# Moving eight gate tiles of blocks 2 and 3 from the interleaved gate units into the paired seven-product projection phase

A Trainium2 kernel in raw Bass, reviewed for correctness before it was run.

## The reference

~~~python
import math
import jax, jax.numpy as jnp
from jax import lax
import numpy as np
D_MODEL = 1024
BATCH = 1
SEQ = 2048
DEPTH = 1
CHUNK = 64
Q_BLOCK = 128
ATT_HEADS = 4
ATT_HEAD_DIM = 64
ATT_V_DIM = 2 * ATT_HEAD_DIM
ATT_QK_WIDTH = 2 * ATT_HEADS * ATT_HEAD_DIM
ATT_WIDTH = ATT_HEADS * ATT_V_DIM
CONV_WIDTH = D_MODEL // 2
CONV_K = 3
ROPE_THETA = 500000.0
ROPE_DIM = ATT_HEAD_DIM // 4
NORM_EPS = 1e-6
SUBLN_EPS = 1e-5
N_BRANCH = 2
SPLIT_SIZES = (ATT_QK_WIDTH, ATT_QK_WIDTH, ATT_WIDTH, ATT_WIDTH,
               CONV_WIDTH, CONV_WIDTH, CONV_WIDTH, CONV_WIDTH,
               D_MODEL, D_MODEL)
IN_WIDTH = sum(SPLIT_SIZES)
kernel_name = "hybrid_diffattn_shortconv_gated_block"
def rmsnorm(x, w, eps):
    xf = x.astype(jnp.float32)
    xf = xf * lax.rsqrt(jnp.mean(xf * xf, axis=-1, keepdims=True) + eps)
    return (xf * w.astype(jnp.float32)).astype(x.dtype)
def partial_rotary(t, positions):
    half = ROPE_DIM // 2
    freqs = ROPE_THETA ** (-jnp.arange(0, ROPE_DIM, 2, dtype=jnp.float32) / ROPE_DIM)
    ang = positions.astype(jnp.float32)[..., None] * freqs
    cos = jnp.cos(ang)[:, :, None, :].astype(t.dtype)
    sin = jnp.sin(ang)[:, :, None, :].astype(t.dtype)
    t1, t2, rest = t[..., :half], t[..., half:ROPE_DIM], t[..., ROPE_DIM:]
    return jnp.concatenate([t1 * cos - t2 * sin, t2 * cos + t1 * sin, rest], axis=-1)
def diff_attention(q, k, v, positions, lam):
    b, s = q.shape[0], q.shape[1]
    nb = s // Q_BLOCK
    scale = 1.0 / math.sqrt(ATT_HEAD_DIM)
    k_chunk = positions // CHUNK
    q_blocks = jnp.moveaxis(q.reshape(b, nb, Q_BLOCK, 2 * ATT_HEADS, ATT_HEAD_DIM), 1, 0)
    p_blocks = jnp.moveaxis(positions.reshape(b, nb, Q_BLOCK), 1, 0)
    def one_block(args):
        qb, pb = args
        sc = jnp.einsum('bqhd,bkhd->bhqk', qb, k,
                        preferred_element_type=jnp.float32) * scale
        mask = k_chunk[:, None, None, :] <= (pb // CHUNK)[:, None, :, None]
        sc = jnp.where(mask, sc, jnp.finfo(jnp.float32).min)
        pr = jax.nn.softmax(sc, axis=-1).reshape(b, ATT_HEADS, 2, Q_BLOCK, s)
        a = pr[:, :, 0] - lam * pr[:, :, 1]
        return jnp.einsum('bhqk,bkhe->bqhe', a.astype(v.dtype), v)
    out = lax.map(one_block, (q_blocks, p_blocks))
    return jnp.moveaxis(out, 0, 1).reshape(b, s, ATT_HEADS, ATT_V_DIM)
def short_conv(u, w):
    return lax.conv_general_dilated(u, w.astype(u.dtype), window_strides=(1,),
                                    padding=[(CONV_K - 1, 0)],
                                    dimension_numbers=('NWC', 'WIO', 'NWC'),
                                    feature_group_count=CONV_WIDTH)
def setup_inputs(seed: int = 0) -> dict:
    key = jax.random.key(seed)
    ks = jax.random.split(key, 16)
    f32 = jnp.float32
    x = jax.random.normal(ks[0], (BATCH, SEQ, D_MODEL), f32)
    positions = jnp.broadcast_to(jnp.arange(SEQ, dtype=jnp.int32)[None, :], (BATCH, SEQ))
    pre_norm_w = 1.0 + 0.02 * jax.random.normal(ks[1], (DEPTH, D_MODEL), f32)
    w_in = jax.random.normal(ks[2], (DEPTH, D_MODEL, IN_WIDTH), f32) * D_MODEL ** -0.5
    merge_bias = 0.01 * jax.random.normal(ks[3], (DEPTH, N_BRANCH, D_MODEL), f32)
    lambda_q1 = 0.1 * jax.random.normal(ks[4], (DEPTH, ATT_HEAD_DIM), f32)
    lambda_k1 = 0.1 * jax.random.normal(ks[5], (DEPTH, ATT_HEAD_DIM), f32)
    lambda_q2 = 0.1 * jax.random.normal(ks[6], (DEPTH, ATT_HEAD_DIM), f32)
    lambda_k2 = 0.1 * jax.random.normal(ks[7], (DEPTH, ATT_HEAD_DIM), f32)
    subln_w = 1.0 + 0.02 * jax.random.normal(ks[8], (DEPTH, ATT_V_DIM), f32)
    w_att_out = jax.random.normal(ks[9], (DEPTH, ATT_WIDTH, D_MODEL), f32) * ATT_WIDTH ** -0.5
    conv_w = jax.random.normal(ks[10], (DEPTH, CONV_K, 1, CONV_WIDTH), f32) * CONV_K ** -0.5
    w_conv_out = jax.random.normal(ks[11], (DEPTH, CONV_WIDTH, D_MODEL), f32) * CONV_WIDTH ** -0.5
    w_out = jax.random.normal(ks[12], (DEPTH, D_MODEL, D_MODEL), f32) * D_MODEL ** -0.5
    post_norm_w = 1.0 + 0.02 * jax.random.normal(ks[13], (DEPTH, D_MODEL), f32)
    return {"x": x, "positions": positions, "pre_norm_w": pre_norm_w, "w_in": w_in,
            "merge_bias": merge_bias, "lambda_q1": lambda_q1, "lambda_k1": lambda_k1,
            "lambda_q2": lambda_q2, "lambda_k2": lambda_k2, "subln_w": subln_w,
            "w_att_out": w_att_out, "conv_w": conv_w, "w_conv_out": w_conv_out,
            "w_out": w_out, "post_norm_w": post_norm_w}
def reference(x, positions, pre_norm_w, w_in, merge_bias, lambda_q1, lambda_k1,
              lambda_q2, lambda_k2, subln_w, w_att_out, conv_w, w_conv_out,
              w_out, post_norm_w):
    b, s, _ = x.shape
    split_idx = list(np.cumsum(SPLIT_SIZES)[:-1])
    for layer in range(DEPTH):
        lambda_init = 0.8 - 0.6 * math.exp(-0.3 * layer)
        h = rmsnorm(x, pre_norm_w[layer], NORM_EPS)
        proj = h @ w_in[layer]
        (q, k, v, z_att, gb, gc, u, z_conv, g_att, g_conv) = jnp.split(proj, split_idx, axis=-1)
        q = partial_rotary(q.reshape(b, s, 2 * ATT_HEADS, ATT_HEAD_DIM), positions)
        k = partial_rotary(k.reshape(b, s, 2 * ATT_HEADS, ATT_HEAD_DIM), positions)
        v = v.reshape(b, s, ATT_HEADS, ATT_V_DIM)
        lam = (jnp.exp(jnp.sum(lambda_q1[layer].astype(jnp.float32) * lambda_k1[layer].astype(jnp.float32)))
               - jnp.exp(jnp.sum(lambda_q2[layer].astype(jnp.float32) * lambda_k2[layer].astype(jnp.float32)))
               + lambda_init)
        att = diff_attention(q, k, v, positions, lam)
        att = rmsnorm(att, subln_w[layer], SUBLN_EPS) * (1.0 - lambda_init)
        att = att.reshape(b, s, ATT_WIDTH) * jax.nn.silu(z_att)
        y_att = att @ w_att_out[layer]
        cv = gb * short_conv(gc * u, conv_w[layer])
        y_conv = (cv * jax.nn.silu(z_conv)) @ w_conv_out[layer]
        m = (jax.nn.sigmoid(g_att + merge_bias[layer, 0]) * y_att
             + jax.nn.sigmoid(g_conv + merge_bias[layer, 1]) * y_conv)
        x = x + rmsnorm(m @ w_out[layer], post_norm_w[layer], NORM_EPS)
    return x
_drawn_inputs = setup_inputs
def setup_inputs(seed=0):
    import zlib
    import numpy as np
    out = dict(_drawn_inputs(seed))
    spreads = {}
    factors = {'merge_bias': 8.0,
     'lambda_k1': 3.875,
     'lambda_q2': 4.14,
     'subln_w': 5.938,
     'post_norm_w': 3.885}
    for name, (base, spread) in spreads.items():
        noise = np.random.default_rng([zlib.crc32(name.encode()), seed]).standard_normal(out[name].shape)
        drawn = base * np.exp(spread * noise) if base else spread * noise
        out[name] = __import__('jax').numpy.asarray(drawn.astype(out[name].dtype))
    for name, factor in factors.items():
        out[name] = (out[name] * factor).astype(out[name].dtype)
    return out
~~~

## The kernel before

This version passed the check below.

Parts that the change does not touch are left out, as marked.

~~~python
from contextlib import ExitStack
import numpy as np
import concourse.bass as bass
import concourse.mybir as mybir
from concourse.alu_op_type import AluOpType as ALU
ACT = mybir.ActivationFunctionType
F32 = mybir.dt.float32
F32R = mybir.dt.float32r
I32 = mybir.dt.int32
AX_X = mybir.AxisListType.X
P = 128
D = 1024
S = 2048
KT = D // P
CHUNK_SHIFT = 6
VH = 4
SH = 2 * VH
HD = 64
VD = 128
WIDTH = 512
ROPE = HD // 4
HALF = ROPE // 2
REST = HD - ROPE
THETA = 500000.0
EPS = 1e-6
SUB_EPS = 1e-5
LAMBDA_INIT = 0.8 - 0.6
SCALE = HD ** -0.5
MASKED = -1e30
LOWEST = -3e38
BLK = 512
NB = S // BLK
NT = S // P
QPB = BLK // P
QK_TILES = 8
Z_TILES = 4
CONV_TILES = 16
GATE_TILES = 16
N_TILES = QK_TILES + Z_TILES + CONV_TILES + GATE_TILES
Z0 = QK_TILES
C0 = Z0 + Z_TILES
G0 = C0 + CONV_TILES
LINE = QK_TILES + Z_TILES + CONV_TILES
CONV_P = Z_TILES
QK_P = CONV_P + CONV_TILES
PIECES = GATE_TILES + KT
QK_ORDER = (0, 1, 4, 5, 2, 3, 6, 7)
LINE_PAIRS = LINE // 2
PAIR_ORDER = (0, 1, 2, 3, 10, 4, 5, 11, 6, 7, 8, 9, 12, 13)
ONE_PAIR = ("P1", "P5", "P6", "P7", "P2", "P4", "P3")
FIRST_TWO = ("P1", "P2", "P5", "P6", "P7", "P4", "P3")
LAST_TWO = ("P1", "P5", "P6", "P7", "P4", "P2", "P3")
X, Y = LINE_PAIRS - 2, LINE_PAIRS - 1
PRODUCTS = ([(q, x) for x in FIRST_TWO for q in (0, 1)] + [(q, x) for q in range(2, X) for x in ONE_PAIR]
            + [(q, x) for x in LAST_TWO for q in (X, Y)])
POS = {qx: i for i, qx in enumerate(PRODUCTS)}
S_SUMS = ("S1", "S2", "S3", "S4")
S_POS = {qx: i for i, qx in enumerate(
    [(q, x) for x in S_SUMS for q in (0, 1)] + [(q, x) for q in range(2, X) for x in S_SUMS]
    + [(q, x) for x in S_SUMS for q in (X, Y)])}
SUM_POS = {qx: i for i, qx in enumerate(
# ... lines 62 to 64 left out
A_SLOTS = 6
# ... lines 66 to 73 left out
SEQ = ([(p, b) for p in range(LINE) for b in (0, 1)]
       + [(tile(q, x), b) for x, b in ((0, 2), (1, 3), (1, 2), (0, 3)) for q in (0, 1)]
       + [(tile(q, x), b) for q in range(2, X) for x, b in ((0, 2), (1, 2), (0, 3), (1, 3))]
       + [(tile(q, x), b) for x, b in ((1, 3), (1, 2), (0, 2), (0, 3)) for q in (X, Y)])
AT = {pb: i for i, pb in enumerate(SEQ)}
H_ORDER = (2, 0, 1, 3)
FIRST_PAIR_P = QK_P + 4
SLOTS = 14
TURN = (6.28125, 0.00193500518798828125, 3.01991693e-07)
ROUND = 1.5 * 2 ** 23
PI_BELOW = 3.1415925
TILES = VH * NT
PAIRS = TILES // 2
QB = 2 * P
UNITS = GATE_TILES * NB
PER_UNIT = 3 * KT
LEAD = 2 * PER_UNIT
K_IN, V_IN, Q_IN = 2 * 16, 16, 4 * 16
RING = 5
WO_ORDER = (4, 5, 7, 0, 1, 2, 3, 6)
WO_AT = ((0, 1), (2, 3), (4,), (5,), (6,), (7,), (), ())
WO_KEPT = 3
USES = 2 * KT + 2 * QPB
def tile_of(p):
    return p + Z0 if p < QK_P else QK_ORDER[p - QK_P]
def kind_of(p):
    return "z" if p < CONV_P else "conv" if p < QK_P else "qk"
def place_of(p):
    return p if p < CONV_P else (p - CONV_P) % 4 if p < QK_P else tile_of(p) % 4
def stores_of(p):
    if kind_of(p) == "conv":
        return 1 if place_of(p) == 3 else 0
    if kind_of(p) == "qk":
        return 4 if place_of(p) == 0 else len(segments(place_of(p)))
    return 1
def segments(j):
    at, out = (j - 1) * P, []
    while at < j * P:
        to = min(j * P, (at // REST + 1) * REST)
        out.append((at - (j - 1) * P, to - (j - 1) * P, at // REST * HD + ROPE + at % REST))
        at = to
    return out
def stage_at(p, b):
    return (AT[p - 1 if kind_of(p) == "conv" and place_of(p) == 3 else p, b] + 2) % 4
def stored_to(p, i):
    last = max(AT[x, y] for x, y in SEQ if QK_P <= x < p)
    return NT // 4 + sum(stores_of(x) for x, y in SEQ[:last + 1] if stage_at(x, y) == i)
def stored_before(p, b):
    return NT // 4 + sum(stores_of(x) for x, y in SEQ[:AT[p, b]] if stage_at(x, y) == stage_at(p, b))
def stored_in_all(i):
    return NT // 4 + sum(stores_of(x) for x, y in SEQ if stage_at(x, y) == i)
def done_at(p, b):
    return NT + AT[p, b] + 1
def nth(p, b, kind, places):
    return sum(kind_of(x) == kind and (kind == "z" or place_of(x) in places) for x, _ in SEQ[:AT[p, b] + 1])
def nth_sigmoid(p, b):
# ... lines 130 to 144 left out
class Plan:
# ... lines 146 to 168 left out
    def keys(self, G):
        return P * (self.tile(G)[1] + 1) if self.causal else S
# ... lines 171 to 221 left out
def build(nc, t):
    with ExitStack() as whole:
        def sem(name):
            return whole.enter_context(nc.semaphore(name))
        def held(name, shape, dt=F32, ctx=whole):
            return ctx.enter_context(nc.sbuf_tensor(name, shape, dt))
        def scratch(name, shape):
            return nc.dram_tensor(name, shape, F32, kind="Internal").ap()
        bank = [whole.enter_context(nc.psum_tensor(f"bank{i}", [P, 512], F32)) for i in range(8)]
# ... lines 231 to 453 left out
        block = whole.enter_context(nc.Block())
        def by_plan(eng, attend):
            eng.wait_ge(flag_ready, 1)
            causal = eng.value_load(causal_flag[0:1, 0:1], min_val=0, max_val=1)
            with eng.If(causal == 1):
# ... lines 459 to 463 left out
        def columns(i):
            return i // QPB, slice(i % QPB * P, (i % QPB + 1) * P)
        def h_slot(bb, k):
            i = (KT * bb + k) % SLOTS
            return ht[H_ORDER[0]][:, i] if i < KT else hx[i - KT][:]
        def unit_weights(u):
            return first_w[u] if u < 2 else w[u % 2]
        def pieces_at(p):
            q = 2 * (p - CONV_P - 2)
            return (q, q + 1) if 0 <= q < PIECES else (None, None)
        def formed(eng, p, b):
            q, side = PAIR_ORDER.index(p // 2), p % 2
            if b < 2:
                eng.wait_ge(proj_done, AT[p, b] + 1)
            elif (side, b) == (0, 2):
                eng.wait_ge(proj_done, product_at(POS[q, "P2"]))
            elif (side, b) == (1, 3):
                eng.wait_ge(sum_done, SUM_POS[q, "C22"] + 1)
            elif (side, b) == (1, 2):
                eng.wait_ge(sum_done, SUM_POS[q, "C21"] + 1)
            else:
                eng.wait_ge(sum_done, SUM_POS[q, "C12"] + 1)
        raw_pair = (raw, raw_late)
        def half_of(tile, h):
            return tile[:, h * 512:h * 512 + 512].rearrange("p (k c) -> p k c", c=P)
        def a_source(i):
            q, x = PRODUCTS[i]
            if x in ("P1", "P2", "P4"):
                return half_of(raw_pair[q % 2][x == "P4"], 0 if x == "P1" else 1)
            return (s_3 if x == "P7" else s_124)[q % 2][:].rearrange("p (k c) -> p k c", c=P)
        def a_slot(i):
            return a_op[i % A_SLOTS]
        def t_place(x, k):
            return ht[(x - 1) // 2][:, (x - 1) % 2 * 4 + k]
        def t_source(x, k):
            return {1: t_14, 2: t_2, 3: t_3, 4: t_14}[x][k][:]
        def store_rest(eng, p, b):
            st = stage_at(p, b)
            eng.wait_ge(dve_done, done_at(p, b))
            for lo, hi, row in segments(place_of(p)):
                eng.dma_start(qk_s[tile_of(p) // 4, :, row:row + hi - lo, b * BLK:(b + 1) * BLK]
                              .rearrange("s p e -> p s e"), stage[st][lo:hi]).then_inc(stored[st], 16)
        T_SUMS, T_ORDER = (3, 1, 2, 4), (1, 2, 3, 4)
        def wa_group(m):
            return 0 if m < 3 else 1 if m == 3 else m // 2
        def ring_at(n, i):
            return (n * USES + i) % RING
        def ring_count(n, i):
            return (n * USES + i) // RING + 1
        def rows_before(n, i):
            return sum(x % USES >= 2 * KT for x in range((n * USES + i) % RING, n * USES + i, RING))
        @block.sync
        def _(sp):
            def load_x(i):
# ... lines 518 to 544 left out
            for i in range(NT):
                if i + 7 < NT:
                    load_x(i + 7)
                sp.wait_ge(dve_done, i + 1)
                sp.dma_start(v_s[:, :, i].rearrange("h p s e -> p h s e"), by_heads(i)).then_inc(stored[i % 4], 16)
            sp.wait_ge(v_done, NT)
            sp.dma_start(cos_z[:].bitcast(I32), t["positions"].to_broadcast([P, S])).then_inc(pos_in, 16)
# ... lines 552 to 571 left out
            def store_piece(q):
                sp.wait_ge(piece_lo_done, q + 1)
                sp.dma_start(split_s[q], piece[q % 2][:].bitcast(F32)).then_inc(piece_stored[q % 2], 16)
            def load_half_pair(q, x):
                if q == 0:
                    sp.wait_ge(w_lo_done, LINE - 2 + x + 5)
                    sp.wait_ge(w_hi_done, LINE - 2 + x + 5)
                elif q == 1:
                    sp.wait_ge(ht_stored, 16 * 2 * (NB - 1))
                    sp.wait_ge(t_sum, 8)
                else:
# ... lines 583 to 586 left out
            def load_tables(half):
                cs = slice(half * S // 2, (half + 1) * S // 2)
                sp.dma_start(cos_t[:], rope_s[0, :, cs]).then_inc(table_in, 16)
                sp.dma_start(sin_t[:], rope_s[1, :, cs]).then_inc(table_in, 16)
            def before_tile(p):
                if 4 <= p + 2 < LINE:
# ... lines 593 to 609 left out
                    load_piece(1)
                if p == QK_P - 1:
                    load_tables(0)
            def store_block(p, b):
                kind, j = kind_of(p), place_of(p)
                st = stage_at(p, b)
                cs = slice(b * BLK, (b + 1) * BLK)
                if kind == "conv" and j != 3:
                    return
                sp.wait_ge(dve_done, done_at(p, b))
                if kind == "z":
                    sp.dma_start(z_s[p * P:(p + 1) * P, cs], stage[st][:, 0, :]).then_inc(stored[st], 16)
                elif kind == "conv":
                    c0 = (p - CONV_P) // 4 * P
                    sp.dma_start(cv_s[:, c0:c0 + P, cs].rearrange("s p e -> p s e"), stage[st][:]
                                 ).then_inc(stored[st], 16)
                elif j:
                    for lo, hi, row in segments(j):
                        sp.dma_start(qk_s[tile_of(p) // 4, :, row:row + hi - lo, cs].rearrange("s p e -> p s e"),
                                     stage[st][lo:hi]).then_inc(stored[st], 16)
                else:
                    for half in range(2):
                        rows = qk_s[tile_of(p) // 4, half, :, cs].rearrange("(h r) n -> h r n", r=HD)
                        for a in range(2):
                            sp.dma_start(rows[:, a * HALF:(a + 1) * HALF, :], stage[st][a * HD:(a + 1) * HD, half, :]
                                         ).then_inc(stored[st], 16)
            for p in range(LINE):
                qa, qb = pieces_at(p)
# ... lines 638 to 657 left out
            def load_q(plan, B):
                pair, ti = plan.tile(2 * B)
                qs = slice(ti // 2 * QB, ti // 2 * QB + QB)
                for half in range(2):
                    for at in (0, HD):
                        sp.dma_start(q_st[B % 2][at:at + HD, half].bitcast(F32),
                                     qk_s[0, half, pair * P:(pair + 1) * P, qs].rearrange("(h j) n -> j h n", h=2)
                                     ).then_inc(q_loaded[B % 2], 16)
            def load_unit(u, half=None):
                if u >= 4:
                    if half:
                        sp.wait_ge(unit_done, u - 1)
                    else:
                        sp.wait_ge(unit_half, u - 1)
                for x in range(2) if half is None else (half,):
                    sp.dma_start(unit_weights(u)[:, :, 4 * x:4 * x + 4].bitcast(F32),
                                 split_s[u % GATE_TILES].rearrange("p s (k c) -> p s k c", k=KT)[:, :, 4 * x:4 * x + 4]
                                 ).then_inc(first_in[u] if u < 2 else unit_w[2 * (u % 2) + x], 16)
            for q in (0, 1):
                store_block(tile(q, 0), 2)
            for q in (2, 3):
                for x in range(2):
                    load_half_pair(q, x)
            for b, x in ((3, 1), (2, 1)):
                for q in (0, 1):
                    store_block(tile(q, x), b)
            for x in range(2):
                load_half_pair(4, x)
            for q in (0, 1):
# ... lines 687 to 708 left out
            load_unit(0)
            load_unit(1)
            for c in range(BLK, S, BLK):
                load_k(Plan(True), 0, c)
            sp.wait_ge(proj_done, product_at(POS[X, "P2"] - 1))
            load_unit(2)
            load_v(Plan(True), 0, 0)
            sp.wait_ge(proj_done, product_at(POS[X, "P3"] - 1))
            load_unit(3)
            for c in range(BLK, S, BLK):
                load_v(Plan(True), 0, c)
            def store_gate(u):
                g, bb = u % GATE_TILES, u // GATE_TILES
                sp.wait_ge(gate_out, u + 1)
                c0 = H_ORDER[bb] * BLK
                sp.dma_start(gate_s[g * P:(g + 1) * P, c0:c0 + BLK], gate_st[u % 2][:]
                             ).then_inc(gate_stored[u % 2], 16)
            def load_h(bb, k):
                sp.dma_start(h_slot(bb, k).bitcast(F32), ht_s[bb - 1][:, k]).then_inc(ht_in[k // 2], 16)
            def store_att(plan, B):
                pair, ti = plan.tile(2 * B)
                sp.wait_ge(o_lo_done, B + 1)
                sp.dma_start(att_s[:, pair * VD:(pair + 1) * VD, ti // 2 * QB:ti // 2 * QB + QB]
                             .rearrange("s p e -> p s e"), o_st[B % 2][:]).then_inc(att_stored[B % 2], 16)
            def load_branch(n, k):
                b = NB - 1 - n
                src = (att_s, cv_s)[k // 4]
                sp.dma_start(br[k][:].bitcast(F32),
                             src[:, k % 4 * P:(k % 4 + 1) * P, b * BLK:(b + 1) * BLK].rearrange("s p n -> p s n")
                             ).then_inc(br_in[k // 4], 16)
            def load_wa(m):
                sp.dma_start(wa[m][:].bitcast(F32), split_s[GATE_TILES + m].rearrange("p s (k c) -> p s k c", k=KT)
                             ).then_inc(wa_in[wa_group(m)], 16)
# ... lines 742 to 755 left out
                    else:
                        sp.wait_ge(m_lo_done, was_n * KT + was // 2 + 1)
                if i < 2 * KT:
                    r0 = (i % 2) * D + (i // 2) * P
                    src = gate_s[r0:r0 + P, b * BLK:(b + 1) * BLK]
                else:
                    r0 = b * BLK + (i - 2 * KT) // 2 * P
                    src = t["x"][r0:r0 + P, (i % 2) * 512:(i % 2) * 512 + 512]
                sp.dma_start(ring[place][:], src).then_inc(ring_loaded[place], 16)
            def gates(part):
                for x in range(part[0], part[1]):
                    u, i = divmod(x, PER_UNIT)
                    bb, g = divmod(u, GATE_TILES)
                    if g == GATE_TILES - 1 and i == 5 and bb < NB - 1:
                        sp.wait_ge(ht_free, bb + 1)
                        for k in (6, 7):
                            load_h(bb + 1, k)
                    if i == PER_UNIT // 2 - 1 and 4 <= u + 2 < UNITS:
                        load_unit(u + 2, 0)
                    if i == PER_UNIT - 1:
                        if 4 <= u + 2 < UNITS:
                            load_unit(u + 2, 1)
                        if u >= 1:
                            store_gate(u - 1)
                        if u == 1:
                            for x, s_ in enumerate(stored):
                                sp.wait_ge(s_, 16 * stored_in_all(x))
                        if g % 2 == 1 and g < 12 and bb < NB - 1:
                            load_h(bb + 1, g // 2)
                        if bb == NB - 1 and g in (1, 3, 5):
                            load_wa(g // 2)
            def attend(plan):
                gates((0, LEAD))
                for R in plan.rounds:
                    G = R + 1
                    pair = G // NT
                    if G % 2 == 0 and 2 <= G < TILES - 2:
                        sp.wait_ge(qk_done, 2 * plan.before(G))
                        load_q(plan, G // 2 + 1)
                    if R >= 5 and R % 2 == 1 and R <= TILES + 3:
                        store_att(plan, (R - 5) // 2)
                    if R % 2 == 0 and 2 <= R <= TILES:
                        B = R // 2 - 1
                        if B >= 2:
                            sp.wait_ge(o_gated, B - 1)
                        pr, ti = plan.tile(2 * B)
                        sp.dma_start(z_in[B % 2][:], z_s[pr * VD:(pr + 1) * VD, ti // 2 * QB:ti // 2 * QB + QB]
                                     ).then_inc(z_loaded[B % 2], 16)
                    if R % 2 == 1 and 3 <= R <= TILES + 1:
                        B = (R - 3) // 2
# ... lines 806 to 840 left out
                for s_ in gate_stored:
                    sp.wait_ge(s_, 16 * (UNITS - 6) // 2)
                for i in range(2):
                    ring_load(0, i)
# ... lines 845 to 852 left out
                ring_load(0, 4)
                sp.wait_ge(unit_done, UNITS)
                load_wa(4)
                for s_ in att_stored:
# ... lines 857 to 866 left out
            for s_ in gate_stored:
                sp.wait_ge(s_, 16 * UNITS // 2)
            for i in range(RING, 2 * KT):
                ring_load(0, i)
# ... lines 871 to 891 left out
            for place, s_ in enumerate(y_stored):
                sp.wait_ge(s_, 16 * rows_before(NB, (place - NB * USES) % RING))
        @block.gpsimd
        def _(pool):
# ... lines 896 to 901 left out
            pool.wait_ge(ht_lo_done, 2 * NT)
            pool.wait_ge(dve_done, done_at(QK_P - 1, 1))
            for s_ in piece_stored:
                pool.wait_ge(s_, 16 * PIECES // 2)
# ... lines 906 to 927 left out
            for k in range(4):
                t_sums(3, k)
            pool.wait_ge(dve_done, done_at(QK_P + 2, 1))
            for k in range(4):
                t_sums(1, k)
# ... lines 933 to 967 left out
            for x in S_SUMS:
                for q in (X, Y):
                    s_sums(q, x)
            pool.wait_ge(proj_done, product_at(len(PRODUCTS) - 1))
            nc.gpsimd.memset(zeros[:], 0.0).then_inc(fills_ready, 1)
            nc.gpsimd.memset(eps_fill[:], VD * SUB_EPS).then_inc(fills_ready, 1)
            def attend(plan):
# ... lines 975 to 977 left out
                for G in range(TILES):
                    for i, (c, wide) in enumerate(plan.chunks(G)):
# ... lines 980 to 983 left out
                        nc.gpsimd.tensor_scalar(mask[m % 2][:, 0:wide], kc[:, c:c + wide],
                                                qc[:, plan.tile(G)[1]:plan.tile(G)[1] + 1],
# ... lines 986 to 994 left out
        def _(pe):
# ... lines 996 to 1010 left out
            for i in range(NT):
                if 2 <= i < NT - 1:
                    turn_x(i + 1)
                if i >= 4:
                    pe.wait_ge(dve_done, i - 3)
                b, cs = columns(i)
                for k in range(KT):
# ... lines 1018 to 1027 left out
            for p in range(LINE):
                pe.wait_ge(w_hi_done, p + 5)
                pe.wait_ge(w_lo_done, p + 5)
                for b in range(2):
                    pe.wait_ge(dve_done, done_at(p - 2, b) if p >= 2 else NT - NB + (b + 1))
                    for k in range(KT):
                        mm = split_product(bank[bank_at(p, b)][:], (w[p % 2][:, 0, k, :], w[p % 2][:, 1, k, :]),
                                           (ht[b][:, k, 0, :], ht[b][:, k, 1, :]), k == 0, k == KT - 1)
                    mm.then_inc(proj_done, 1)
            def product(i):
# ... lines 1038 to 1041 left out
                if x == "P1":
                    out, right = bank[base + 2], ht[2][:, 0:4]
                    if q >= 2:
                        pe.wait_ge(dve_done, done_at(tile(q - 2, 0), 2))
                elif x == "P2":
                    out, right = bank[base + 2], ht[2][:, 4:8]
                    pe.wait_ge(p1_out, q + 1)
                elif x == "P5":
                    out, right = bank[base + 3], ht[0][:, 0:4]
                    if q >= 2:
                        pe.wait_ge(dve_done, done_at(tile(q - 2, 0), 3))
                elif x == "P3":
                    out, right = bank[base + 3], ht[3][:, 4:8]
                    pe.wait_ge(sum_done, SUM_POS[q, "C22"] + 1)
                elif x == "P6":
                    out, right = bank[base], ht[0][:, 4:8]
                    pe.wait_ge(dve_done, done_at(tile(q - 2, 1), 2) if q >= 2 else done_at(LINE - 2 + q, 0))
                elif x == "P4":
                    out, right = bank[base], ht[1][:, 4:8]
                    pe.wait_ge(sum_done, SUM_POS[q, "U2"] + 1)
                else:
                    out, right = bank[base + 1], ht[1][:, 0:4]
                    pe.wait_ge(dve_done, done_at(tile(q - 2, 1), 3) if q >= 2 else done_at(LINE - 2 + q, 1))
                for k in range(4):
                    if q == 0 and x in ("P5", "P6", "P7", "P4"):
# ... lines 1067 to 1078 left out
            def attend(plan):
                def score(G, c, wide, h):
                    ti = plan.tile(G)[1]
# ... lines 1082 to 1104 left out
                def values(G, c, wide):
                    B = G // 2
# ... lines 1107 to 1125 left out
                def square_sums(B):
                    pe.wait_ge(sq_done, B + 1)
                    if B:
                        pe.wait_ge(ln_done, B)
                    pe.wait_ge(es_ready, 2 * (B + 1))
                    nc.tensor.matmul(bank[7][:, QB:2 * QB], ones[:], o_sq[:], start=True, stop=False)
                    for i in range(2):
                        q0 = QB + plan.tile(2 * B + i)[1] % 2 * P
                        mm = nc.tensor.matmul(bank[7][:, q0:q0 + P], es[(2 * B + i) % 4][:], ident[:],
                                              start=False, stop=i == 1)
                    mm.then_inc(ss_done, 1)
                def gates(part):
                    for x in range(part[0], part[1]):
                        u, i = divmod(x, PER_UNIT)
                        k, term = divmod(i, 3)
                        bb, g = divmod(u, GATE_TILES)
                        if i == 0:
                            if u < 2:
                                pe.wait_ge(first_in[u], 32)
                            else:
                                pe.wait_ge(unit_w[2 * (u % 2)], 16 * (u // 2))
                            if u >= 2:
                                pe.wait_ge(gate_out, u - 1)
                        if i == PER_UNIT // 2 and u >= 2:
                            pe.wait_ge(unit_w[2 * (u % 2) + 1], 16 * (u // 2))
                        if bb and g == 0 and term == 0 and k % 2 == 0:
                            pe.wait_ge(ht_in[k // 2], 32 * bb)
                        mm = nc.tensor.matmul(bank[2 + u % 2][:], unit_weights(u)[:, term // 2, k, :],
                                              h_slot(bb, k)[:, term % 2, :], start=i == 0, stop=i == PER_UNIT - 1)
                        if i == PER_UNIT // 2 - 1:
                            mm.then_inc(unit_half, 1)
                        elif i == PER_UNIT - 1:
                            mm.then_inc(unit_done, 1)
                        elif g == GATE_TILES - 1 and i == 5 and bb < NB - 1:
                            mm.then_inc(ht_free, 1)
                pe.wait_ge(dve_done, done_at(tile(X, 0), 2))
                gates((0, PER_UNIT))
                pe.wait_ge(dve_done, done_at(tile(X, 0), 3))
                gates((PER_UNIT, LEAD))
                pe.wait_ge(dve_done, done_at(tile(Y, 0), 3))
                for R in plan.rounds:
                    steps = plan.round(R)
# ... lines 1168 to 1178 left out
            by_plan(pe, attend)
            pe.wait_ge(gate_out, UNITS)
            for n in range(NB):
                for m in range(KT):
# ... lines 1183 to 1218 left out
        def _(act):
# ... lines 1220 to 1258 left out
            for i in range(NT):
                act.wait_ge(v_done, i + 1)
                if i >= 4:
                    act.wait_ge(stored[i % 4], 16 * (i // 4))
                nc.scalar.activation(by_heads(i)[:, :, 0].bitcast(F32R),
                                     bank[4 + i % 4][:].rearrange("p (h e) -> p h e", h=VH), ACT.Copy
# ... lines 1265 to 1279 left out
            def before_tile(p):
                if p + 1 < LINE:
                    tile_w(p + 1)
                if p == CONV_P:
                    act.wait_ge(cols_in, 48)
                    act.wait_ge(table_step, 14)
                    nc.scalar.activation(cos_z[:], cos_z[:], ACT.Sin).then_inc(table_sin, 1)
                    nc.scalar.activation(sin_z[:], sin_z[:], ACT.Sin, scale=rope_cols[:, 1:2]).then_inc(table_sin, 1)
            def put_out(p, b):
                kind, j = kind_of(p), place_of(p)
                bk = bank[bank_at(p, b)]
                st = stage_at(p, b)
                if kind == "conv" and j < 3:
                    return
                if not (kind == "qk" and j == 0):
                    formed(act, p, b)
                if kind != "conv":
                    act.wait_ge(stored[st], 16 * stored_before(p, b))
                if kind == "z":
                    nc.scalar.activation(stage[st][:, 0, :], bk[:], ACT.Sigmoid).then_inc(sig_done, 1)
                elif kind == "conv":
                    before = tmp_user_before(p, b)
                    if before is not None:
                        act.wait_ge(dve_done, done_at(*before))
                    nc.scalar.activation(tmp[b % 2][:], bk[:], ACT.Sigmoid).then_inc(sig_done, 1)
                    act.wait_ge(cv_done, nth(p, b, "conv", (3,)))
                    nc.scalar.activation(stage[st][:, 0, :].bitcast(F32R), tmp[b % 2][:], ACT.Copy
                                         ).then_inc(hi_done, 1)
                elif j == 0:
                    act.wait_ge(rot_sum, nth(p, b, "qk", (0,)))
                    nc.scalar.activation(stage[st][:, 0, :].bitcast(F32R), tmp[0][:], ACT.Copy
                                         ).then_inc(hi_done, 1)
# ... lines 1312 to 1314 left out
            def split_a(i):
# ... lines 1316 to 1324 left out
                elif i >= 2:
                    act.wait_ge(proj_done, (LINE - 2 + i // 2) * 2)
                else:
                    act.wait_ge(ht_stored, 16 * 2 * (NB - 1))
                    act.wait_ge(t_sum, 8)
                nc.scalar.activation(a_slot(i)[:, 0], a_source(i), ACT.Copy).then_inc(w_hi_done, 1)
            def split_t(x):
                for k in range(4):
                    act.wait_ge(t_sum, 4 * T_SUMS.index(x) + k + 1)
                    act.wait_ge(proj_done, AT[LINE - 1, (x - 1) // 2] + 1)
                    if k == 0:
                        act.wait_ge(ht_stored, 16 * 2 * (NB - 1))
                    nc.scalar.activation(t_place(x, k)[:, 0], t_source(x, k), ACT.Copy).then_inc(ht_hi_done, 1)
            def take_p1(q):
# ... lines 1339 to 1389 left out
                put_out(tile(q, 0), 3)
                put_out(tile(q, 1), 3)
            i = POS[X, LAST_TWO[0]] + A_SLOTS
            for j in range(4):
                split_a(i + j)
            for j, q in enumerate((X, Y)):
                take_p1(q)
                split_a(i + 4 + j)
            split_a(i + 6)
            split_a(i + 7)
            for x, b in ((1, 3), (1, 2), (0, 2), (0, 3)):
                for q in (X, Y):
                    put_out(tile(q, x), b)
                for q in (X, Y):
                    store_rest(act, tile(q, x), b)
            def sigmoids(n, m):
                for half in range(2):
                    o = 2 * m + half
                    act.wait_ge(ring_loaded[ring_at(n, o)], 16 * ring_count(n, o))
                    r = ring[ring_at(n, o)][:]
                    nc.scalar.activation(r, r, ACT.Sigmoid, bias=bias[:, half * KT + m:half * KT + m + 1]
                                         ).then_inc(gate_ready, 1)
            nc.scalar.preload_act_table_set("natural_log_exp_and_others")
            act.wait_ge(lam_step, 2)
            nc.scalar.activation(lam[:, 4:6], lam[:, 2:4], ACT.Exp).then_inc(lam_step, 1)
            def attend(plan):
                def exps(G, h):
# ... lines 1417 to 1420 left out
                def at_split(G, c, wide):
# ... lines 1422 to 1424 left out
                    q0 = plan.tile(G)[1] % 2 * P
# ... lines 1426 to 1503 left out
        def _(dve):
# ... lines 1505 to 1540 left out
            for i in range(NT):
                dve.wait_ge(v_hi_out, i + 1)
                nc.vector.tensor_tensor(by_heads(i)[:, :, 1].bitcast(F32R),
                                        bank[4 + i % 4][:].rearrange("p (h e) -> p h e", h=VH),
                                        by_heads(i)[:, :, 0], ALU.subtract).then_inc(dve_done, 1)
                if i + 2 < NT:
                    ht_split(i + 2)
# ... lines 1548 to 1589 left out
            def chunk_ids():
# ... lines 1591 to 1604 left out
                nc.vector.tensor_reduce(flags[:, 0, :], by_tile, AX_X, ALU.max).then_inc(flag_step, 1)
                nc.vector.tensor_reduce(flags[:, 1, :], by_tile, AX_X, ALU.min).then_inc(flag_step, 1)
                dve.wait_ge(flag_step, 3)
                nc.vector.tensor_tensor(flags[:, 2, 0:NT - 1], flags[:, 1, 1:NT], flags[:, 0, 0:NT - 1], ALU.is_gt
                                        ).then_inc(flag_step, 1)
                dve.wait_ge(flag_step, 4)
                nc.vector.tensor_reduce(flags[:, 3, 0:1], flags[:, 2, 0:NT - 1], AX_X, ALU.min).then_inc(flag_step, 1)
                dve.wait_ge(flag_step, 5)
                nc.vector.tensor_copy(causal_flag[:], flags[:, 3, 0:1]).then_inc(flag_ready, 1)
# ... lines 1614 to 1617 left out
                    chunk_ids()
            def put_out(p, b):
                kind, j = kind_of(p), place_of(p)
                bk = bank[bank_at(p, b)]
                at = b % 2 * BLK
                cs = slice(at, at + BLK)
                hi, lo = stage[stage_at(p, b)][:, 0, :], stage[stage_at(p, b)][:, 1, :]
                if kind == "conv" or j == 0:
                    dve.wait_ge(dve_done, done_at(p, b) - 1)
                if kind == "z":
                    dve.wait_ge(sig_done, nth_sigmoid(p, b))
                    nc.vector.tensor_tensor(hi, bk[:], hi, ALU.mult).then_inc(dve_done, 1)
                elif kind == "qk" and j > 0:
                    dve.wait_ge(hi_done, nth_hi(p, b))
                    nc.vector.tensor_tensor(lo.bitcast(F32R), bk[:], hi, ALU.subtract).then_inc(dve_done, 1)
                elif kind == "qk":
                    turn = nth(p, b, "qk", (0,))
                    dve.wait_ge(table_in, 32 if b < 2 else 64)
                    formed(dve, p, b)
                    nc.vector.tensor_tensor(tmp[0][:], bk[:], cos_t[:, cs], ALU.mult).then_inc(rot_cos, 1)
                    for a in (0, HD):
                        nc.vector.tensor_tensor(tmp[1][HD - a:P - a, :], bk[a:a + HD, :], sin_t[a:a + HD, cs],
                                                ALU.mult).then_inc(rot_sin, 1)
                    dve.wait_ge(rot_cos, turn)
                    dve.wait_ge(rot_sin, 2 * turn)
                    nc.vector.tensor_tensor(tmp[0][:], tmp[0][:], tmp[1][:], ALU.add).then_inc(rot_sum, 1)
                    dve.wait_ge(hi_done, nth_hi(p, b))
                    nc.vector.tensor_tensor(lo.bitcast(F32R), tmp[0][:], hi, ALU.subtract).then_inc(dve_done, 1)
                elif j == 0:
                    formed(dve, p, b)
                    nc.vector.tensor_copy(cu[:, 2 + at:2 + at + BLK], bk[:]).then_inc(dve_done, 1)
                elif j == 1:
                    formed(dve, p, b)
                    c = cu[:, 2 + at:2 + at + BLK]
                    nc.vector.tensor_tensor(c, bk[:], c, ALU.mult).then_inc(dve_done, 1)
                elif j == 2:
                    it = (p - CONV_P) // 4
# ... lines 1655 to 1672 left out
                    formed(dve, p, b)
                    dve.wait_ge(stored[stage_at(p, b)], 16 * stored_before(p, b))
                    nc.vector.tensor_tensor(lo, bk[:], t0, ALU.mult).then_inc(dve_done, 1)
                else:
                    t0 = tmp[b % 2][:]
                    silu = nth(p, b, "conv", (3,))
                    dve.wait_ge(sig_done, nth_sigmoid(p, b))
                    nc.vector.tensor_tensor(t0, bk[:], t0, ALU.mult).then_inc(silu_done, 1)
                    dve.wait_ge(silu_done, silu)
                    nc.vector.tensor_tensor(t0, t0, lo, ALU.mult).then_inc(cv_done, 1)
                    dve.wait_ge(hi_done, nth_hi(p, b))
                    nc.vector.tensor_tensor(lo.bitcast(F32R), t0, hi, ALU.subtract).then_inc(dve_done, 1)
            def split_a(i):
                if i < len(PRODUCTS):
# ... lines 1687 to 1818 left out
            def attend(plan):
# ... lines 1820 to 1855 left out
                def at_split(G, c, wide):
                    o = plan.before(G) + c // BLK
                    q0 = plan.tile(G)[1] % 2 * P
# ... lines 1859 to 1946 left out
def kernel(**inputs):
# ... lines 1948 to 1954 left out
    rope = np.stack([np.tile(freq, 2 * SH), np.repeat(np.float32([1, -1]), HD)], axis=1)
# ... lines 1956 to 1968 left out
    for name, value in arrays.items():
        value = np.ascontiguousarray(value)
        feed[f"in_{name}"] = value
        tensors[name] = nc.dram_tensor(f"in_{name}", value.shape, mybir.dt.from_np(value.dtype),
                                       kind="ExternalInput").ap()
    tensors["out"] = nc.dram_tensor("out_0", (S, D), F32, kind="ExternalOutput").ap()
# ... lines 1975 to 1978 left out
~~~

## The change

The projection phase already forms two tiles over blocks 2 and 3 with seven half-depth products instead of eight. The change adds four pairs of gate tiles to that phase, copies their sums through the `stage` buffers and stores them in `gate_s`. The units that run beside attention then skip gates 0 to 7 for those two blocks, which cuts them from 64 to 48. The pair order is rearranged so that the last two pairs are plain gate pairs, which need only a copy and a store.

~~~diff
--- before.py
+++ after.py
@@ -44,10 +44,11 @@
 CONV_P = Z_TILES
 QK_P = CONV_P + CONV_TILES
 PIECES = GATE_TILES + KT
 QK_ORDER = (0, 1, 4, 5, 2, 3, 6, 7)
-LINE_PAIRS = LINE // 2
-PAIR_ORDER = (0, 1, 2, 3, 10, 4, 5, 11, 6, 7, 8, 9, 12, 13)
+GATE_PAIRS = 4
+LINE_PAIRS = LINE // 2 + GATE_PAIRS
+PAIR_ORDER = (0, 1, 2, 3, 12, 10, 4, 5, 13, 11, 6, 7, 14, 8, 9, 15, 16, 17)
 ONE_PAIR = ("P1", "P5", "P6", "P7", "P2", "P4", "P3")
 FIRST_TWO = ("P1", "P2", "P5", "P6", "P7", "P4", "P3")
 LAST_TWO = ("P1", "P5", "P6", "P7", "P4", "P2", "P3")
 X, Y = LINE_PAIRS - 2, LINE_PAIRS - 1
@@ -84,9 +85,11 @@
 PI_BELOW = 3.1415925
 TILES = VH * NT
 PAIRS = TILES // 2
 QB = 2 * P
-UNITS = GATE_TILES * NB
+UNIT = [(bb, g) for bb in range(NB) for g in range(0 if H_ORDER[bb] < 2 else 2 * GATE_PAIRS, GATE_TILES)]
+UNITS = len(UNIT)
+FIRST_G = [min(g for b, g in UNIT if b == bb) for bb in range(NB)]
 PER_UNIT = 3 * KT
 LEAD = 2 * PER_UNIT
 K_IN, V_IN, Q_IN = 2 * 16, 16, 4 * 16
 RING = 5
@@ -94,11 +97,11 @@
 WO_AT = ((0, 1), (2, 3), (4,), (5,), (6,), (7,), (), ())
 WO_KEPT = 3
 USES = 2 * KT + 2 * QPB
 def tile_of(p):
-    return p + Z0 if p < QK_P else QK_ORDER[p - QK_P]
+    return p + Z0 if p < QK_P else QK_ORDER[p - QK_P] if p < LINE else G0 + p - LINE
 def kind_of(p):
-    return "z" if p < CONV_P else "conv" if p < QK_P else "qk"
+    return "z" if p < CONV_P else "conv" if p < QK_P else "qk" if p < LINE else "gate"
 def place_of(p):
     return p if p < CONV_P else (p - CONV_P) % 4 if p < QK_P else tile_of(p) % 4
 def stores_of(p):
     if kind_of(p) == "conv":
@@ -496,14 +499,8 @@
         def t_place(x, k):
             return ht[(x - 1) // 2][:, (x - 1) % 2 * 4 + k]
         def t_source(x, k):
             return {1: t_14, 2: t_2, 3: t_3, 4: t_14}[x][k][:]
-        def store_rest(eng, p, b):
-            st = stage_at(p, b)
-            eng.wait_ge(dve_done, done_at(p, b))
-            for lo, hi, row in segments(place_of(p)):
-                eng.dma_start(qk_s[tile_of(p) // 4, :, row:row + hi - lo, b * BLK:(b + 1) * BLK]
-                              .rearrange("s p e -> p s e"), stage[st][lo:hi]).then_inc(stored[st], 16)
         T_SUMS, T_ORDER = (3, 1, 2, 4), (1, 2, 3, 4)
         def wa_group(m):
             return 0 if m < 3 else 1 if m == 3 else m // 2
         def ring_at(n, i):
@@ -618,8 +615,11 @@
                     return
                 sp.wait_ge(dve_done, done_at(p, b))
                 if kind == "z":
                     sp.dma_start(z_s[p * P:(p + 1) * P, cs], stage[st][:, 0, :]).then_inc(stored[st], 16)
+                elif kind == "gate":
+                    sp.dma_start(gate_s[(p - LINE) * P:(p - LINE + 1) * P, cs], stage[st][:, 0, :]
+                                 ).then_inc(stored[st], 16)
                 elif kind == "conv":
                     c0 = (p - CONV_P) // 4 * P
                     sp.dma_start(cv_s[:, c0:c0 + P, cs].rearrange("s p e -> p s e"), stage[st][:]
                                  ).then_inc(stored[st], 16)
@@ -670,9 +670,9 @@
                     else:
                         sp.wait_ge(unit_half, u - 1)
                 for x in range(2) if half is None else (half,):
                     sp.dma_start(unit_weights(u)[:, :, 4 * x:4 * x + 4].bitcast(F32),
-                                 split_s[u % GATE_TILES].rearrange("p s (k c) -> p s k c", k=KT)[:, :, 4 * x:4 * x + 4]
+                                 split_s[UNIT[u][1]].rearrange("p s (k c) -> p s k c", k=KT)[:, :, 4 * x:4 * x + 4]
                                  ).then_inc(first_in[u] if u < 2 else unit_w[2 * (u % 2) + x], 16)
             for q in (0, 1):
                 store_block(tile(q, 0), 2)
             for q in (2, 3):
@@ -717,9 +717,9 @@
             load_unit(3)
             for c in range(BLK, S, BLK):
                 load_v(Plan(True), 0, c)
             def store_gate(u):
-                g, bb = u % GATE_TILES, u // GATE_TILES
+                bb, g = UNIT[u]
                 sp.wait_ge(gate_out, u + 1)
                 c0 = H_ORDER[bb] * BLK
                 sp.dma_start(gate_s[g * P:(g + 1) * P, c0:c0 + BLK], gate_st[u % 2][:]
                              ).then_inc(gate_stored[u % 2], 16)
@@ -764,9 +764,10 @@
                 sp.dma_start(ring[place][:], src).then_inc(ring_loaded[place], 16)
             def gates(part):
                 for x in range(part[0], part[1]):
                     u, i = divmod(x, PER_UNIT)
-                    bb, g = divmod(u, GATE_TILES)
+                    bb, g = UNIT[u]
+                    at = g - FIRST_G[bb]
                     if g == GATE_TILES - 1 and i == 5 and bb < NB - 1:
                         sp.wait_ge(ht_free, bb + 1)
                         for k in (6, 7):
                             load_h(bb + 1, k)
@@ -779,12 +780,12 @@
                             store_gate(u - 1)
                         if u == 1:
                             for x, s_ in enumerate(stored):
                                 sp.wait_ge(s_, 16 * stored_in_all(x))
-                        if g % 2 == 1 and g < 12 and bb < NB - 1:
-                            load_h(bb + 1, g // 2)
-                        if bb == NB - 1 and g in (1, 3, 5):
-                            load_wa(g // 2)
+                        if 1 <= at <= 6 and bb < NB - 1:
+                            load_h(bb + 1, at - 1)
+                        if bb == NB - 1 and at in (1, 3, 5):
+                            load_wa(at // 2)
             def attend(plan):
                 gates((0, LEAD))
                 for R in plan.rounds:
                     G = R + 1
@@ -1137,9 +1138,9 @@
                 def gates(part):
                     for x in range(part[0], part[1]):
                         u, i = divmod(x, PER_UNIT)
                         k, term = divmod(i, 3)
-                        bb, g = divmod(u, GATE_TILES)
+                        bb, g = UNIT[u]
                         if i == 0:
                             if u < 2:
                                 pe.wait_ge(first_in[u], 32)
                             else:
@@ -1147,9 +1148,9 @@
                             if u >= 2:
                                 pe.wait_ge(gate_out, u - 1)
                         if i == PER_UNIT // 2 and u >= 2:
                             pe.wait_ge(unit_w[2 * (u % 2) + 1], 16 * (u // 2))
-                        if bb and g == 0 and term == 0 and k % 2 == 0:
+                        if bb and g == FIRST_G[bb] and term == 0 and k % 2 == 0:
                             pe.wait_ge(ht_in[k // 2], 32 * bb)
                         mm = nc.tensor.matmul(bank[2 + u % 2][:], unit_weights(u)[:, term // 2, k, :],
                                               h_slot(bb, k)[:, term % 2, :], start=i == 0, stop=i == PER_UNIT - 1)
                         if i == PER_UNIT // 2 - 1:
@@ -1288,9 +1289,9 @@
             def put_out(p, b):
                 kind, j = kind_of(p), place_of(p)
                 bk = bank[bank_at(p, b)]
                 st = stage_at(p, b)
-                if kind == "conv" and j < 3:
+                if kind == "gate" or kind == "conv" and j < 3:
                     return
                 if not (kind == "qk" and j == 0):
                     formed(act, p, b)
                 if kind != "conv":
@@ -1398,11 +1399,12 @@
             split_a(i + 6)
             split_a(i + 7)
             for x, b in ((1, 3), (1, 2), (0, 2), (0, 3)):
                 for q in (X, Y):
-                    put_out(tile(q, x), b)
-                for q in (X, Y):
-                    store_rest(act, tile(q, x), b)
+                    p = tile(q, x)
+                    act.wait_ge(dve_done, done_at(p, b))
+                    act.dma_start(gate_s[(p - LINE) * P:(p - LINE + 1) * P, b * BLK:(b + 1) * BLK],
+                                  stage[stage_at(p, b)][:, 0, :]).then_inc(stored[stage_at(p, b)], 16)
             def sigmoids(n, m):
                 for half in range(2):
                     o = 2 * m + half
                     act.wait_ge(ring_loaded[ring_at(n, o)], 16 * ring_count(n, o))
@@ -1626,8 +1628,12 @@
                     dve.wait_ge(dve_done, done_at(p, b) - 1)
                 if kind == "z":
                     dve.wait_ge(sig_done, nth_sigmoid(p, b))
                     nc.vector.tensor_tensor(hi, bk[:], hi, ALU.mult).then_inc(dve_done, 1)
+                elif kind == "gate":
+                    formed(dve, p, b)
+                    dve.wait_ge(stored[stage_at(p, b)], 16 * stored_before(p, b))
+                    nc.vector.tensor_copy(hi, bk[:]).then_inc(dve_done, 1)
                 elif kind == "qk" and j > 0:
                     dve.wait_ge(hi_done, nth_hi(p, b))
                     nc.vector.tensor_tensor(lo.bitcast(F32R), bk[:], hi, ALU.subtract).then_inc(dve_done, 1)
                 elif kind == "qk":
~~~

## The check

The check is the build for the chip, then a run in the instruction-level simulator with its race detector on. The run must end, and the outputs must be finite and agree with the reference within bounds. The ways it can end:

A. it passes
B. a data race: two accesses to the same memory (SBUF, PSUM or DRAM) that nothing orders, a PSUM bank conflict among them
C. a semaphore race: a wait that different increments can meet, or an increment or clear that is not ordered with a wait and can change what the wait sees
D. deadlock or hang: instructions wait on each other for ever, whether the build finds the cycle, the simulator stops, or the run times out
E. NaN or inf turns up in an output or on the way
F. wrong values: finite, but they differ from the reference by more than the check allows
G. a read of memory that was never written or still holds another tile's data, or an access out of bounds
H. the build refuses the kernel: no space, an operand or instruction that the hardware rules do not allow, or a check of the builder such as low-precision accumulation
I. the chip stops the program with an error

## The review, before the run

**Units.** `H_ORDER` is (2, 0, 1, 3), so `UNIT` holds 8+16+16+8 = 48 entries. `FIRST_G` is (8, 0, 0, 8).

- `load_h` at `1 <= at <= 6` brings k = 0..5 within any block of eight units. k = 6, 7 still wait for `ht_free`, and the PE waits `32 * bb`. Safe.
- Slots modulo 14: bb=2 takes 2..9 and bb=3 takes 10..13, 0..3. For k = 0..5 each is overwritten only after `load_unit(u + 2, 1)` has waited for unit u. The first `load_h` follows the `stored_in_all` wait. Safe.
- `16 * (UNITS - 6) // 2` covers units 0..41. Gates 8 and 9 of block 3 are units 40 and 41, and gates 0..2 are stored by the new path. Safe.

**Stage buffers.** `stores_of` returns 1 for a gate. DVE waits `16 * stored_before(p, b)` before it writes `hi`. SP or ACT waits `done_at` before storing. The last eight entries reuse each stage once, and ACT issues their stores in `SEQ` order, so there is no cycle. `stored_in_all` counts them, and SP passes that wait before any `ring_load`. Safe.

**PSUM.** X=16 and Y=17 keep the parity of 12 and 13, so units 0 and 1 still take banks 2 and 3 behind `done_at(tile(X, 0), 2)` and `done_at(tile(X, 0), 3)`. Pairs 12 and 13 now run mid-stream, so ACT reads side 0 from PSUM there. It does so behind `formed`, and DVE waits `hi_done` before the bank is released. Safe.

**Order and indices.** `PAIR_ORDER` is a permutation of 0..17 with the conv groups still adjacent. `tile_of` gives G0..G0+7, which matches rows 0..1023 of `gate_s`. The `stored_to(FIRST_PAIR_P, …)` count moves with `SEQ`.

**Operand slots: least trust.** `a_slot(i)` is `a_op[i % A_SLOTS]` with six slots. The definition of `a_op` is not shown, but the first-use waits in `split_a` reveal its layout.

- i = 2, 3 wait `(LINE - 2 + i // 2) * 2` = 54, which is the end of tile 26, the last user of `w[0]`.
- i = 4, 5 wait 56, which is the end of tile 27, the last user of `w[1]`.
- So slots 2, 3 are the halves of `w[0]` and slots 4, 5 the halves of `w[1]`. The sizes fit: 4 KiB per partition for a slot, 8 KiB for a `w` tile.

`load_unit(2)` overwrites `w[0]` after `product_at(POS[X, "P2"] - 1)`. `load_unit(3)` overwrites `w[1]` after `product_at(POS[X, "P3"] - 1)`.

Before the change, `POS[X, "P1"]` = 14 + 10·7 = 84, which is slot 0. P4 of X and Y were products 92, 93 in slots 2, 3. P2 were 94, 95 in slots 4, 5, and P3 were 96, 97 in slots 0, 1. Each wait named exactly the last reader of its buffer.

After the change, `POS[X, "P1"]` = 14 + 14·7 = 112, and 112 % 6 = 4. The rotation has moved by 28 % 6 = 4:

- P4: products 120, 121, slots 0, 1.
- P2: products 122, 123, slots 2, 3 (`w[0]`).
- P3: products 124, 125, slots 4, 5 (`w[1]`).

SP therefore waits only for product 121, then DMAs gate weights into `w[0]`, which products 122 and 123 still have to read. The split that fills slot 3 for product 123 is unordered with that DMA as well. `load_unit(3)` likewise waits for product 123 while 124 and 125 use `w[1]`.

No visible line before these loads gives a stronger order. `load_unit` adds waits only for `u >= 4`, and the K loads depend on earlier products. The PE's `unit_w` waits order units after the DMA, not the DMA after the products. Without a detector the result would be corrupted products, but the race detector should report the overlap first.

Remaining doubt lies in the hidden `a_op` layout and in hidden loops with fixed pair numbers.

A 6%, B 79%, C 2%, D 6%, E 1%, F 3%, G 1%, H 2%, I 0%.

Forecast: B

## The result

The version failed with a data race.

~~~text
RaceCondition: Single-core race (core 0)
WRITE(w0) without proper synchronization with prior op READ(a_op2) which is PE instruction #3322, but this WRITE is only synchronized with PE instructions through #3320. The current op is SDMA packets on HWDGE queue of SP (qSPDynamicHW) engines 0,1,2,3,4,5,6,7,8,9,10,11,12,13,14,15 (#354 on engine 0).
Prior Instruction I-7167 :  PE Matmult out=[dt.float32@bank2_set:[[512, 128], [1, 512]]] in=[dt.float32r@ht2_set+4608:[[8192, 128], [1, 512]], dt.float32r@a_op2_set:[[1024, 128], [1, 128]]] start_tensor_calc=False stop_tensor_calc=False tile_size=(128, 128) tile_position=(0, 0) 
Current Instruction I-695 :  SP DMACopy wait:S[proj_done]>=178 out=[dt.float32@w0_set:[[2048, 128], [1024, 2], [1, 512]]] in=[dt.float32@split_s_set+2621440:[[1024, 256], [1, 1], [1, 512]]] queue=qSPDynamicHW mode=Copy oob_is_err=True cce_op=AluOpType.bypass single_packet=False ant_dge_precooked=False  update:S[unit_w0]+=16
~~~

## The repair

A later version passed the same check. Against the failing version:

~~~diff
--- before.py
+++ after.py
@@ -704,25 +704,26 @@
             load_q(Plan(True), 0)
             load_q(Plan(True), 1)
             sp.wait_ge(proj_done, product_at(POS[Y, "P6"]))
             load_k(Plan(True), 0, 0)
             sp.wait_ge(proj_done, product_at(POS[Y, "P7"]))
             load_unit(0)
             load_unit(1)
             for c in range(BLK, S, BLK):
                 load_k(Plan(True), 0, c)
-            sp.wait_ge(proj_done, product_at(POS[X, "P2"] - 1))
+            sp.wait_ge(proj_done, product_at(POS[Y, "P4"]))
+            load_v(Plan(True), 0, 0)
+            sp.wait_ge(proj_done, product_at(POS[Y, "P2"]))
             load_unit(2)
-            load_v(Plan(True), 0, 0)
-            sp.wait_ge(proj_done, product_at(POS[X, "P3"] - 1))
-            load_unit(3)
             for c in range(BLK, S, BLK):
                 load_v(Plan(True), 0, c)
+            sp.wait_ge(proj_done, product_at(POS[Y, "P3"]))
+            load_unit(3)
             def store_gate(u):
                 bb, g = UNIT[u]
                 sp.wait_ge(gate_out, u + 1)
                 c0 = H_ORDER[bb] * BLK
                 sp.dma_start(gate_s[g * P:(g + 1) * P, c0:c0 + BLK], gate_st[u % 2][:]
                              ).then_inc(gate_stored[u % 2], 16)
             def load_h(bb, k):
                 sp.dma_start(h_slot(bb, k).bitcast(F32), ht_s[bb - 1][:, k]).then_inc(ht_in[k // 2], 16)
             def store_att(plan, B):
~~~

## Why

**The lines.** Operand slots for the paired products rotate: `return a_op[i % A_SLOTS]`, with `A_SLOTS = 6`. `load_unit(2)` and `load_unit(3)` write `w[0]` and `w[1]` through `first_w[u] if u < 2 else w[u % 2]`. The message pairs a write of `w0` with a read of `a_op2`, so slot 2 lies in the bytes of `w[0]`.

SP still guards `load_unit(2)` with `sp.wait_ge(proj_done, product_at(POS[X, "P2"] - 1))`. The change left this line alone. It moved the numbers under it, through `LINE_PAIRS = LINE // 2 + GATE_PAIRS`.

**Before.** X was 12, so `POS[X, "P1"]` = 14 + 10·7 = 84. In `LAST_TWO` order P4 of X and Y were products 92 and 93 (slots 2, 3), P2 were 94 and 95 (slots 4, 5), and P3 were 96 and 97 (slots 0, 1). The wait ended with product 93, the last reader of slots 2 and 3. The wait for `load_unit(3)` ended with product 95, the last reader of slots 4 and 5.

**After.** X is 16, so `POS[X, "P1"]` = 14 + 14·7 = 112. Each pair adds seven products over six slots, so four pairs turn the rotation by 28 % 6 = 4. P4 are now products 120 and 121 (slots 0, 1), P2 are 122 and 123 (slots 2, 3), and P3 are 124 and 125 (slots 4, 5). The same wait ends with product 121, just before the readers of slots 2 and 3.

**The message.**
- `wait:S[proj_done]>=178` is 56 line tiles (28 tiles, two blocks each) plus 122 products, which is the end of product 121.
- `split_s_set+2621440` divided by 128·2·1024 is 10, and `UNIT[2]` is (0, 10), so the write is `load_unit(2)`.
- The PE read takes `ht2_set+4608` = 4·1024 + 512, inside `ht[2][:, 4:8]`, and writes `bank2`. That is a P2. The only P2 after product 121 with slot 2 is product 122, that of X.

**The repair.** Two lines cure it. `load_unit(2)` now follows `product_at(POS[Y, "P2"])`, product 123, the last reader of slots 2 and 3. `load_unit(3)` now follows `product_at(POS[Y, "P3"])`, product 125, the last product of all. No later product uses these slots, and the wait is on the readers' own completion. This is a real order and does not merely silence the check.

`product_at(POS[Y, "P4"])` is the old product 121 under another name. The `load_v` calls keep their waits (products 121 and 123). They move only so that the later weight loads do not hold them back.

The repaired waits are still matched by hand to this rotation. With a different number of pairs P3 could land in slots 2 and 3, and `load_unit(2)` would again be early (not run).

**Not settled.** The message names one conflict. That `load_unit(3)` also overlapped slots 4 and 5 follows from the arithmetic and from the waits in `split_a`, but no run shows it. No run shows whether any output value had become wrong.

## On a chip

The fault could do harm on a chip: the DMA into `w[0]` may start once product 121 is done, and gate weights that land before products 122 and 123 have read slots 2 and 3 would give finite but wrong gate sums for block 2, with nothing to report it. Whether it does depends on timing. This rests on the code and on the Trainium skill, "Trainium Architecture — The Big Picture", which says that engines run in parallel, synchronise only through semaphores, and that unsynchronised access to one memory is a real hazard.

## The review in hindsight

The review named the cause and the letter. The deciding step was to find where the slots lie from the first-use waits of `split_a` ("slots 2, 3 are the halves of `w[0]`") and then redo `POS[X, "P1"]` modulo six: "After the change, `POS[X, "P1"]` = 14 + 14·7 = 112, and 112 % 6 = 4." From there it gave products 122 and 123 as the unguarded readers and product 121 as the end of the wait; the tool's message decodes to a read by product 122 and a wait that ends with product 121. It also compared with the passing version, where each wait fell exactly on the last reader.

One sentence claims too much: "Without a detector the result would be corrupted products". No time was worked out there. The message lists the read as the prior operation, and the run shows only that nothing orders the two, not that wrong bytes were read.

## What to carry to other kernels

When a change lengthens a sequence whose items take buffers by index modulo a count, recompute the slot of every item near the end, where the buffers pass to another use. A wait written as "the product before P2" protects a buffer only while no later product uses that buffer, so untouched waits need the same check as edited ones. Four added pairs of seven products turned six slots by four, and a wait that had been exact fell short by two products. Buffers that share bytes under two names, such as `a_op[2]` and `w[0]` here, need the check for both names.
